# A change to a kernel

A Trainium2 kernel in Tile for eight cores. Each change is traced through the code before it is run; then its result is given, and at the end why.

## The inputs

From the reference program:

~~~python
D_MODEL = 2048
BATCH = 1
SEQ = 1024
DEPTH = 1
HEAD_DIM = 64
N_HEADS_DIL = 12
DIL_PATTERNS = ((128, 1), (512, 4), (2048, 16))
DIL_BLOCK = 128
N_HEADS_GLA = 4
GLA_DK = 128
GLA_DV = 256
GLA_GATE_RANK = 16
GLA_TAU = 16.0
GLA_CHUNK = 64
N_HEADS_MEM = 4
MEM_LEN = 256
REL_BUCKETS = 32
REL_MAX_DIST = 2048
EPS = 1e-6
NEG_INF = -1e30
D_DIL = N_HEADS_DIL * HEAD_DIM
D_GLA_K = N_HEADS_GLA * GLA_DK
D_GLA_V = N_HEADS_GLA * GLA_DV
D_MEM = N_HEADS_MEM * HEAD_DIM
D_MIX = D_DIL + D_GLA_V + D_MEM
IN_SIZES = (D_DIL, D_DIL, D_DIL,
            D_GLA_K, D_GLA_K, D_GLA_V,
            GLA_GATE_RANK,
            D_MEM,
            D_MIX)
D_IN_PROJ = sum(IN_SIZES)
IN_SPLIT_IDX = tuple(int(i) for i in np.cumsum(IN_SIZES)[:-1])
kernel_name = "hybrid_dilated_gla_memory_block"
_drawn_inputs = setup_float32
def setup_float32(seed: int = 0) -> dict:
    key = jax.random.key(0)
    ks = jax.random.split(key, 12)
    nrm = lambda k, shape, s: jax.random.normal(k, shape, jnp.float32) * s
    return {
        "x": nrm(ks[0], (BATCH, SEQ, D_MODEL), 1.0),
        "mem": nrm(ks[1], (BATCH, MEM_LEN, D_MODEL), 1.0),
        "norm_pre_w": 1.0 + nrm(ks[2], (DEPTH, D_MODEL), 0.02),
        "w_in": nrm(ks[3], (DEPTH, D_MODEL, D_IN_PROJ), D_MODEL ** -0.5),
        "rel_bias": nrm(ks[4], (REL_BUCKETS, N_HEADS_DIL), 0.1),
        "w_gla_gate2": nrm(ks[5], (DEPTH, GLA_GATE_RANK, D_GLA_K), GLA_GATE_RANK ** -0.5),
        "b_gla_gate": nrm(ks[6], (DEPTH, D_GLA_K), 0.1),
        "gla_norm_w": 1.0 + nrm(ks[7], (DEPTH, GLA_DV), 0.02),
        "mem_norm_w": 1.0 + nrm(ks[8], (DEPTH, D_MODEL), 0.02),
        "w_mem_kv": nrm(ks[9], (DEPTH, D_MODEL, 2 * D_MEM), D_MODEL ** -0.5),
        "w_out": nrm(ks[10], (DEPTH, D_MIX, D_MODEL), D_MIX ** -0.5),
        "norm_post_w": 1.0 + nrm(ks[11], (DEPTH, D_MODEL), 0.02),
    }
def setup_float32(seed=0):
    import zlib
    import numpy as np
    out = dict(_drawn_inputs(seed))
    spreads = {}
    factors = {'rel_bias': 6.885, 'gla_norm_w': 4.005, 'mem_norm_w': 8.0, 'norm_post_w': 4.111}
    for name, (base, spread) in spreads.items():
        noise = np.random.default_rng([zlib.crc32(name.encode()), seed]).standard_normal(out[name].shape)
        drawn = base * np.exp(spread * noise) if base else spread * noise
        out[name] = __import__('jax').numpy.asarray(drawn.astype(out[name].dtype))
    for name, factor in factors.items():
        out[name] = (out[name] * factor).astype(out[name].dtype)
    return out
def setup_inputs():
    return {k: jnp.asarray(v).astype(jnp.bfloat16) for k, v in setup_float32(0).items()}
~~~

## The kernel

This version passes the check below. Parts that the changes do not touch are left out, as marked.

~~~python
import math
import ml_dtypes
import numpy as np
from concourse import bass, mybir
from concourse.libnrt import (
    TRN2_NUM_CORES_PER_NODE,
    PhysicalAddress,
    get_dma_mask_from_physical,
    logical_to_physical_core_id,
)
from concourse.kernels.custom_comms.operand import DstId, remote_transfer
BF16 = mybir.dt.bfloat16
# ... lines 13 to 15 left out
AX = mybir.AxisListType
# ... lines 17 to 19 left out
NH = 3
# ... lines 21 to 55 left out
        logical_to_physical_core_id(lg, node, trn_type="TRN2")
        for lg in range(TRN2_NUM_CORES_PER_NODE)
    ]
def transfer(arm, rank, mask, sem, src, dst):
    lg = arm.logical - arm.logical % 8 + rank
    base = arm.pa.phys - arm.pa.phys % TRN2_NUM_CORES_PER_NODE
# ... lines 62 to 73 left out
def legal_mask(arm, rank):
    lg = arm.logical - arm.logical % 8 + rank
# ... lines 76 to 87 left out
def kernel(tc, ins, outs):
    nc = tc.nc
    out = outs[0]
    V, S, T, G = nc.vector, nc.scalar, nc.tensor, nc.gpsimd
# ... lines 92 to 94 left out
    d, da = nc.sync.dma_start, nc.scalar.dma_start
    ds = bass.ds
    ident_d = nc.inline_tensor(np.eye(128, dtype=ml_dtypes.bfloat16), name="ident_c")
# ... lines 98 to 111 left out
    with (
        tc.sbuf_pool(name="sb", bufs=1) as sb,
        tc.psum_pool(name="acc", bufs=3) as accp,
        tc.psum_pool(name="tmp", bufs=5) as tmpp,
    ):
        def acc(name, shape=(128, 512), dt=F32):
            return accp.tile(list(shape), dt, name=name, tag="acc")
# ... lines 119 to 135 stand in the diff
        Wq = sb.tile([128, 16, 320], BF16, name="Wq", tag="A", bufs=2)
        Wv = sb.tile([128, 16, 512], BF16, name="Wv", tag="w16")
        Wqk = sb.tile([128, 16, 256], BF16, name="Wqk", tag="Wqk")
        Wg = sb.tile([128, 16, 576], BF16, name="Wg")
        Wm = sb.tile([128, 16, 128], BF16, name="Wm", tag="row", bufs=4)
        xr = [sb.tile([128, 2048], BF16, name=f"xr{t}", tag="row", bufs=4) for t in range(4)]
        def load_v(k0):
            ks = slice(k0, k0 + 8)
            d(out=Wv[:, ks, 0:256], in_=W[:, ks, ds(3328 + 256 * p, 256)])
            d(out=Wv[:, ks, 256:512], in_=W[:, ks, ds(1536 + 192 * p, 256)])
# ... lines 146 to 155 stand in the diff
            d(out=Wk[:, ks, 64:320], in_=W[:, ks, ds(768 + 192 * p, 256)])
            d(out=Wk[:, ks, 0:64], in_=W[:, ks, 4352:4416])
        for k0 in (0, 8):
            ks = slice(k0, k0 + 8)
            d(out=Wq[:, ks, 0:64], in_=W[:, ks, ds(4368 + 64 * p, 64)])
            d(out=Wq[:, ks, 64:320], in_=W[:, ks, ds(192 * p, 256)])
        eps = sb.tile([128, 1], F32, name="eps")
        V.memset(eps[:], EPS)
        onesm = sb.tile([128, 512], BF16, name="onesm")
        G.memset(onesm[:], 1.0)
        reset = sb.tile([128, 512], BF16, name="reset")
        G.memset(reset[:], 1.0)
        G.memset(reset[:, 0:512:64], 0.0)
        vrow = sb.tile([128, 4, 384], BF16, name="vrow")
        vph = sb.tile([128, 4, 384], BF16, name="vph")
        G.memset(vrow[:], 1.0)
        G.memset(vph[:], 1.0)
# ... lines 173 to 206 stand in the diff
        cmask = cst[:, 512:640].unsqueeze(1).to_broadcast([128, 4, 128])
        rt = sb.tile([128, 2], F32, name="rt")
        d(out=rt[:], in_=rt_d[ds(pid, 1), :, :].rearrange("o q c -> (o q) c"))
        g2w = sb.tile([16, 128], BF16, name="g2w")
        da(out=g2w[:], in_=ins["w_gla_gate2"][0])
        mr = []
        for t in range(2):
            mt_ = sb.tile([128, 2048], BF16, name=f"mr{t}", tag="row", bufs=4)
            d(out=mt_[:], in_=mem[0, 128 * t : 128 * t + 128, :])
# ... lines 216 to 223 stand in the diff
            ja = sb.tile([128, 1024], BF16, name=f"ja_{tag}", tag="PT", bufs=2)
            jv = sb.tile([128, 1024], BF16, name=f"jv_{tag}", tag="PT", bufs=2)
            S.activation(out=ja[:], in_=row[:, 0:1024], func=AF.Square, accum_out=ss[:, 0:1])
            V.tensor_tensor_reduce(
                out=jv[:], in0=row[:, 1024:2048], in1=row[:, 1024:2048], scale=1.0, scalar=0.0,
                op0=ALU.mult, op1=ALU.add, accum_out=ss[:, 1:2],
            )
            rstd = sb.tile([128, 2], F32, name=f"rstd_{tag}")
# ... lines 232 to 241 stand in the diff
                for i in range(8):
                    k = 8 * g + i
                    T.transpose(pt[:, i, :], xr[t][:, 128 * k : 128 * k + 128], ident[:])
                if g == 0:
                    V.tensor_tensor(
                        out=xT[:, 0:8, ts_], in0=pt[:], in1=nwb[:, 0:8].unsqueeze(2).to_broadcast([128, 8, 128]), op=ALU.mult
                    )
                else:
                    for i in range(8):
                        S.activation(out=xT[:, 8 + i, ts_], in_=pt[:, i, :], func=AF.Copy, scale=nvec[:, 8 + i : 9 + i])
        gv = sb.tile([128, 4, 256], BF16, name="gv")
        kglr = sb.tile([128, 512], BF16, name="kglr")
        k12 = sb.tile([128, 512], BF16, name="k12")
        qz = [sb.tile([128, 512], BF16, name=f"qz{h}") for h in range(4)]
        qb = [sb.tile([128, 512], BF16, name=f"qb{h}") for h in range(3)]
# ... lines 257 to 262 left out
        krz = sb.tile([128, 2, 4, 128], BF16, name="krz")
        G.memset(krz[64:128, 0], 0.0)
        G.memset(krz[0:64, 1], 0.0)
        rk12 = sb.tile([128, 512], BF16, name="rk12")
        rk0 = sb.tile([128, 512], BF16, name="rk0")
# ... lines 268 to 270 left out
        def mm(o, l, r, k):
            T.matmul(o, l, r, start=(k == 0), stop=(k == 15))
        def full(W_, c0, name):
            ps = acc(name)
# ... lines 275 to 280 stand in the diff
                V.tensor_scalar(
                    out=qb[h][HP[h], :].rearrange("q (b c j) -> q b j c", b=4, c=4),
                    in0=ps[HP[h], :].rearrange("q (b j c) -> q b j c", b=4, c=4),
                    scalar1=0.125, scalar2=None, op0=ALU.mult,
                )
# ... lines 286 to 322 stand in the diff
            J = sb.tile([128, 8], F32, name=f"J{h}", tag="J", bufs=3)
            for c in range(4):
                cs = slice(32 * c, 32 * c + 32)
                V.tensor_tensor(out=J[cs, 0:4], in0=Mn[cs, 0:4], in1=mp[cs, :, 4 + c], op=ALU.min)
                V.tensor_tensor(out=J[cs, 4:8], in0=Mn[cs, 4:8], in1=mp[cs, :, c], op=ALU.min)
            P = sb.tile([128, 8, 256], BF16, name=f"P{h}", tag="P", bufs=2)
# ... lines 329 to 344 stand in the diff
        sg = [sb.tile([128, 512], BF16, name=f"sg{i}") for i in range(4)]
        def finish_head(ob, olo, mi, name):
            rd_ = sb.tile([128, 512], F32, name=f"rd_{name}", tag="rden", bufs=2)
# ... lines 348 to 356 stand in the diff
                i = u % 4
                if u < 4:
                    od = ob[:, 128 * i : 128 * i + 128].rearrange("q (j c) -> q c j", c=4)
                    vs = (rvl[:, hv] if i == 0 else vrow[:, i - 1, hv], vrow[:, i, hv])
                else:
                    od = ob[:, i:512:4]
                    vs = (rvph[:, i, hv], vph[:, i, hv])
                for s_ in range(2):
                    T.matmul(
                        od, vs[s_], PT[:, u, s_, :],
                        start=(u == 1 and s_ == 0), stop=(u == 7 and s_ == 1),
# ... lines 368 to 382 stand in the diff
            shared_outs=[rk12[:], rk0[:], rvph[:], rvl[:], rst[:]],
            sems=3,
            alternate_barrier_sems=True,
        )
        cc = e1.__enter__()
        def pair_send(sem, items):
            for arm in tc.SwitchCoreId([POOL], n=128):
# ... lines 390 to 493 stand in the diff
            else:
# ... lines 495 to 527 stand in the diff
            held(out=wo[:, 4 * j, :], in_=w_out[0, ds(192 * pj + 64, 128), cols])
            held(out=wo[0:64, 4 * j + 1, :], in_=w_out[0, ds(1792 + 64 * pj, 64), cols])
            held(out=wo[64:128, 4 * j + 1, :], in_=w_out[0, ds(192 * pj, 64), cols])
# ... lines 531 to 537 stand in the diff
            T.matmul(ap_[:, sl], kt[:, sl], qt[:, sl], start=True, stop=True, skip_group_check=True)
        at = sb.tile([128, 512], BF16, name="at")
        V.tensor_tensor(
# ... lines 541 to 546 stand in the diff
        sq = [sb.tile([128, 512], BF16, name=f"sq{i}", tag="th", bufs=2) for i in range(2)]
        for i in range(2):
            dv = slice(128 * i, 128 * i + 128)
            for t in range(4):
                sl = slice(128 * t, 128 * t + 128)
                T.matmul(go[i][:, sl], gv[:, t, dv], at[:, sl], start=(t == 0), stop=False, skip_group_check=True)
            for n in range(1, 8):
                sl = slice(64 * n, 64 * n + 64)
# ... lines 555 to 581 stand in the diff
        fin3 = [sb.tile([128, 2048], BF16, name=f"fin3{r}", tag="row", bufs=4) for r in range(2)]
        f0, f1 = (sb.tile([128, 2, 2048], BF16, name=f"fin{t}", tag="A", bufs=2) for t in range(2))
        f2 = sb.tile([128, 2, 2048], BF16, name="fin2", tag="Wqk")
# ... lines 585 to 592 left out
        def quad_send(sem, src, dst, acquire):
            for arm in tc.SwitchCoreId([POOL], n=512):
                me = arm.logical % 8
                peers = {j: 2 * ((me // 2) ^ j) + me % 2 for j in (1, 2, 3)}
                masks = spread(arm, peers.values())
                cc.remote_dma_fused([
                    transfer(arm, k, masks[k], cc.sems[sem], src, dst(j)) for j, k in peers.items()
# ... lines 600 to 616 stand in the diff
        yr = sb.tile([128, 4], F32, name="yr")
        yw = {}
        def yk(t, j, i, first=False, last=False):
            src = (md if i < 2 else mg)[:, i % 2, :] if j == 0 else (rd if i < 2 else rg)[:, j - 1, i % 2, :]
            T.matmul(ys[t][:], src[:, 128 * t : 128 * t + 128], wo[:, 4 * j + i, :], start=first, stop=last)
        def norm_send(t):
            tr = sb.tile([128, 1], F32, name=f"tr{t}", tag="nm", bufs=4)
# ... lines 624 to 642 left out
            jk = sb.tile([128, 512], BF16, name=f"jk{t}", tag="th", bufs=2)
# ... lines 644 to 660 left out
        part(0, DA, last=True)
        finish_rows(0)
        part(1, DA, last=True)
        finish_rows(1)
        part(2, MB)
        part(2, DA, last=True)
        finish_rows(2)
        ys.append(acc("y3"))
        part(3, GL, first=True)
        part(3, MB)
# ... lines 671 to 676 stand in the diff
                for r in range(2):
                    for c in range(2):
                        r0 = 512 * r + 128 * t + 64 * c
                        d(out=out[0, r0 : r0 + 64, :], in_=fin[r][t][64 * c : 64 * c + 64, :])
~~~

## The check

Each version is built for the chip and then run in the instruction-level simulator with its race detector on. The run must end, and the outputs must be finite and agree with the reference within bounds. A version can fail by a data race, a semaphore race, a deadlock, NaN or inf, wrong values, a read of memory that it has not written, or a refusal by the build. The simulator fills memory that was never written with NaN and refuses most reads of bytes that still belong to an earlier tile. Tile gives a tile its slot at its first write; tiles of one tag take their slots in the order in which the code first writes them, while other ready work may be reordered; a deadlock over slots is found when the kernel is built.

## Change 1, to the kernel above

~~~diff
--- before.py
+++ after.py
@@ -119,17 +119,18 @@
         def tmp(shape, dt, name):
             return tmpp.tile(shape, dt, name=name, tag="tmp")
         S.preload_act_table_set("natural_log_exp_and_others")
+        gd = nc.gpsimd.dma_start
+        vecs = sb.tile([35, 128], BF16, name="vecs")
+        gd(out=vecs[0:16, :], in_=ins["norm_pre_w"][0].rearrange("(k p) -> k p", p=128))
+        gd(out=vecs[16:32, :], in_=ins["mem_norm_w"][0].rearrange("(k p) -> k p", p=128))
+        gd(out=vecs[32:34, :], in_=ins["gla_norm_w"][0].rearrange("(k p) -> k p", p=128))
+        gd(out=vecs[34:35, :], in_=ins["b_gla_gate"][:, :])
+        ident = sb.tile([128, 128], BF16, name="ident")
+        da(out=ident[:], in_=ident_d[:, :])
         rb = sb.tile([32, 3], BF16, name="rb")
         da(out=rb[:], in_=ins["rel_bias"][:, :])
         tab = sb.tile([35, 768], BF16, name="tab", tag="rden", bufs=2)
         da(out=tab[:], in_=tab_d[:, :])
-        ident = sb.tile([128, 128], BF16, name="ident")
-        da(out=ident[:], in_=ident_d[:, :])
-        vecs = sb.tile([35, 128], BF16, name="vecs")
-        da(out=vecs[0:16, :], in_=ins["norm_pre_w"][0].rearrange("(k p) -> k p", p=128))
-        da(out=vecs[16:32, :], in_=ins["mem_norm_w"][0].rearrange("(k p) -> k p", p=128))
-        da(out=vecs[32:34, :], in_=ins["gla_norm_w"][0].rearrange("(k p) -> k p", p=128))
-        da(out=vecs[34:35, :], in_=ins["b_gla_gate"][:, :])
         W = w_in[0].rearrange("(k q) c -> q k c", q=128)
         WM = w_mem[0].rearrange("(k q) c -> q k c", q=128)
         Wk = sb.tile([128, 16, 320], BF16, name="Wk", tag="A", bufs=2)
@@ -146,10 +147,10 @@
         def load_x(t):
             d(out=xr[t][:], in_=x[0, 128 * t : 128 * t + 128, :])
         load_x(0)
+        load_x(1)
         load_v(0)
-        load_x(1)
+        load_x(2)
         load_v(8)
-        load_x(2)
         load_x(3)
         for k0 in (0, 8):
             ks = slice(k0, k0 + 8)
@@ -173,34 +174,36 @@
         mvx = sb.tile([128, 2, 128], BF16, name="mvx")
         G.memset(mvx[:], 1.0)
         nvec = sb.tile([128, 35], F32, name="nvec")
-        vp = tmp([128, 35], BF16, "vp")
-        T.transpose(vp[:], vecs[:], ident[0:35, 0:35])
-        V.tensor_copy(out=nvec[:], in_=vp[:])
+        nwb = sb.tile([128, 16], BF16, name="nwb")
         bg = nvec[:, 34:35]
-        nwb = sb.tile([128, 16], BF16, name="nwb")
-        V.tensor_copy(out=nwb[:], in_=nvec[:, 0:16])
+        def columns():
+            vp = tmp([128, 35], BF16, "vp")
+            T.transpose(vp[:], vecs[:], ident[0:35, 0:35])
+            V.tensor_copy(out=nvec[:], in_=vp[:])
+            V.tensor_copy(out=nwb[:], in_=nvec[:, 0:16])
         rbx = sb.tile([35, 3, 32], BF16, name="rbx")
-        V.memset(rbx[:], 1.0)
-        V.tensor_copy(out=rbx[0:32, :, :], in_=rb[:].unsqueeze(2).to_broadcast([32, 3, 32]))
+        G.memset(rbx[:], 1.0)
         bsrc = sb.tile([32, 2, 3, 384], F32, name="bsrc", tag="st")
-        for pt_ in range(2):
-            for h in range(NH):
-                bp = tmp([32, 384], F32, f"bp{pt_}{h}")
-                T.matmul(bp[:], rbx[:, h, :], tab[:, 384 * pt_ : 384 * pt_ + 384], start=True, stop=True)
-                if h == 1:
-                    S.copy(out=bsrc[:, pt_, h, :], in_=bp[:])
-                else:
-                    V.tensor_copy(out=bsrc[:, pt_, h, :], in_=bp[:])
-        pitch = 6 * 384
-        bd = nc.dram_tensor("bias_scratch", [32, pitch], F32, kind="Internal")
-        d(out=bd[:, :], in_=bsrc[:].rearrange("q a b c -> q (a b c)"))
-        base = bd[:, :]
         bias1 = sb.tile([128, 3, 256], F32, name="bias1")
         bias23 = sb.tile([128, 3, 256], F32, name="bias23")
-        for c in range(4):
-            pr = slice(32 * c, 32 * c + 32)
-            d(out=bias1[pr, :, :], in_=bass.AP(base.tensor, 127 - c, [[pitch - 4, 32], [384, 3], [1, 256]]))
-            d(out=bias23[pr, :, :], in_=bass.AP(base.tensor, 3 * 384 + 127 - 32 * c, [[pitch - 1, 32], [384, 3], [1, 256]]))
+        def bias_tiles():
+            V.tensor_copy(out=rbx[0:32, :, :], in_=rb[:].unsqueeze(2).to_broadcast([32, 3, 32]))
+            for pt_ in range(2):
+                for h in range(NH):
+                    bp = tmp([32, 384], F32, f"bp{pt_}{h}")
+                    T.matmul(bp[:], rbx[:, h, :], tab[:, 384 * pt_ : 384 * pt_ + 384], start=True, stop=True)
+                    if h == 1:
+                        S.copy(out=bsrc[:, pt_, h, :], in_=bp[:])
+                    else:
+                        V.tensor_copy(out=bsrc[:, pt_, h, :], in_=bp[:])
+            pitch = 6 * 384
+            bd = nc.dram_tensor("bias_scratch", [32, pitch], F32, kind="Internal")
+            d(out=bd[:, :], in_=bsrc[:].rearrange("q a b c -> q (a b c)"))
+            base = bd[:, :]
+            for c in range(4):
+                pr = slice(32 * c, 32 * c + 32)
+                d(out=bias1[pr, :, :], in_=bass.AP(base.tensor, 127 - c, [[pitch - 4, 32], [384, 3], [1, 256]]))
+                d(out=bias23[pr, :, :], in_=bass.AP(base.tensor, 3 * 384 + 127 - 32 * c, [[pitch - 1, 32], [384, 3], [1, 256]]))
         cst = sb.tile([128, 640], BF16, name="cst")
         d(out=cst[:], in_=cst_d[:, :])
         selt = cst[:, 0:512].rearrange("q (s c) -> q s c", s=4)
@@ -216,8 +219,6 @@
             mr.append(mt_)
         d(out=Wm[:, :, 0:64], in_=WM[:, :, ds(64 * p, 64)])
         d(out=Wm[:, :, 64:128], in_=WM[:, :, ds(256 + 64 * p, 64)])
-        d(out=Wqk[:, :, 0:128], in_=W[:, :, ds(2816 + 128 * p, 128)])
-        d(out=Wqk[:, :, 128:256], in_=W[:, :, ds(2304 + 128 * p, 128)])
         gnw = nvec[:, 32:34]
         def rms_rows(row, tag):
             ss = sb.tile([128, 2], F32, name=f"ss_{tag}")
@@ -232,10 +233,12 @@
             V.tensor_scalar(out=rstd[:, 0:1], in0=ss[:, 1:2], scalar1=1.0 / 2048, scalar2=EPS, op0=ALU.mult, op1=ALU.add)
             S.activation(out=rstd[:, 1:2], in_=ss[:, 0:1], func=AF.Ln, scale=1.0 / 2048, bias=rstd[:, 0:1])
             S.activation(out=rstd[:, 1:2], in_=rstd[:, 1:2], func=AF.Exp, scale=-0.5)
-            V.tensor_scalar(out=row[:], in0=row[:], scalar1=rstd[:, 1:2], scalar2=None, op0=ALU.mult)
+            for c0 in (0, 1024):
+                V.tensor_scalar(
+                    out=row[:, c0 : c0 + 1024], in0=row[:, c0 : c0 + 1024], scalar1=rstd[:, 1:2], scalar2=None, op0=ALU.mult
+                )
         xT = sb.tile([128, 16, 512], BF16, name="xT")
         def xtile(t):
-            rms_rows(xr[t], f"x{t}")
             ts_ = slice(128 * t, 128 * t + 128)
             for g in range(2):
                 pt = tmp([128, 8, 128], BF16, f"xtp{t}{g}")
@@ -275,6 +278,30 @@
             for k in range(16):
                 mm(ps[:], W_[:, k, c0 : c0 + 128], xT[:, k, :], k)
             return ps
+        jobs, due = [], []
+        def job(W_, c0, name, done):
+            ps = []
+            def step(k):
+                if k == 0:
+                    ps.append(acc(name))
+                mm(ps[0][:], W_[:, k, c0 : c0 + 128], xT[:, k, :], k)
+                if k == 15:
+                    done(ps[0])
+            jobs.extend((step, k) for k in range(16))
+        def later(n, fn):
+            due.append([n, fn])
+        def tick():
+            for e in due:
+                e[0] -= 1
+            for e in [e for e in due if e[0] <= 0]:
+                due.remove(e)
+                e[1]()
+        def fill(n):
+            for _ in range(n):
+                if jobs:
+                    step, k = jobs.pop(0)
+                    step(k)
+                tick()
         def qevac(ps, h):
             S.activation(out=qz[h][HP[h], :], in_=ps[HP[h], :], func=AF.Copy, scale=0.125)
             if h < 3:
@@ -286,37 +313,43 @@
         def ph(ap, c):
             return ap[:, c:512:4]
         heads, lg = {}, {}
-        def qk(h):
-            kh, rkh = (kglr, rk0) if h == 0 else (k12, rk12)
+        def qk_begin(h):
             L = sb.tile([128, 8, 256], F32, name=f"L{h}", tag="A", bufs=2)
             M = sb.tile([128, 8], F32, name=f"M{h}", tag="M", bufs=3)
-            for pair in ((1, 2), (3, 0), (4, 5), (6, 7)):
-                lpp = tmp([128, 2, 256], F32, f"lp{h}{pair[0]}")
-                for i, u in enumerate(pair):
-                    lp = lpp[:, i, :]
-                    if u < 4:
-                        lw = qb[h][:, 128 * u : 128 * u + 128]
-                        if u == 0:
-                            T.matmul(lp[:, 0:128], lw, rkh[:, 384:512], start=True, stop=True, skip_group_check=True)
-                            T.matmul(lp[:, 128:256], lw, kh[:, 0:128], start=True, stop=True, skip_group_check=True)
-                        else:
-                            T.matmul(lp, lw, kh[:, 128 * u - 128 : 128 * u + 128], start=True, stop=True, skip_group_check=True)
+            lg[h] = L, M
+        def qk(h, pi):
+            kh, rkh = (kglr, rk0) if h == 0 else (k12, rk12)
+            if pi == 0:
+                qk_begin(h)
+            L, M = lg[h]
+            pair = ((1, 2), (3, 0), (4, 5), (6, 7))[pi]
+            lpp = tmp([128, 2, 256], F32, f"lp{h}{pair[0]}")
+            for i, u in enumerate(pair):
+                lp = lpp[:, i, :]
+                if u < 4:
+                    lw = qb[h][:, 128 * u : 128 * u + 128]
+                    if u == 0:
+                        T.matmul(lp[:, 0:128], lw, rkh[:, 384:512], start=True, stop=True, skip_group_check=True)
+                        T.matmul(lp[:, 128:256], lw, kh[:, 0:128], start=True, stop=True, skip_group_check=True)
                     else:
-                        c = u - 4
-                        lw = ph(qz[h], c)
-                        T.matmul(lp[:, 0:128], lw, ph(rkh, c), start=True, stop=True, skip_group_check=True)
-                        T.matmul(lp[:, 128:256], lw, ph(kh, c), start=True, stop=True, skip_group_check=True)
-                for i, u in enumerate(pair):
-                    bt = bias23[:, h, :] if u > 3 else (bias1m if u == 0 else bias1)[:, h, :]
-                    V.tensor_tensor_reduce(
-                        out=L[:, u, :], in0=lpp[:, i, :], in1=bt, scale=1.0, scalar=-3e38,
-                        op0=ALU.add, op1=ALU.max, accum_out=M[:, u : u + 1],
-                    )
-            lg[h] = L, M
+                        T.matmul(lp, lw, kh[:, 128 * u - 128 : 128 * u + 128], start=True, stop=True, skip_group_check=True)
+                else:
+                    c = u - 4
+                    lw = ph(qz[h], c)
+                    T.matmul(lp[:, 0:128], lw, ph(rkh, c), start=True, stop=True, skip_group_check=True)
+                    T.matmul(lp[:, 128:256], lw, ph(kh, c), start=True, stop=True, skip_group_check=True)
+            for i, u in enumerate(pair):
+                bt = bias23[:, h, :] if u > 3 else (bias1m if u == 0 else bias1)[:, h, :]
+                V.tensor_tensor_reduce(
+                    out=L[:, u, :], in0=lpp[:, i, :], in1=bt, scale=1.0, scalar=-3e38,
+                    op0=ALU.add, op1=ALU.max, accum_out=M[:, u : u + 1],
+                )
+        def maxima(h):
+            Mn = sb.tile([128, 8], BF16, name=f"Mn{h}", tag="Mn", bufs=3)
+            V.tensor_scalar(out=Mn[:], in0=lg[h][1][:], scalar1=-1.0, scalar2=None, op0=ALU.mult)
+            lg[h] += (Mn,)
         def soften(h):
-            L, M = lg[h]
-            Mn = sb.tile([128, 8], BF16, name=f"Mn{h}", tag="Mn", bufs=3)
-            V.tensor_scalar(out=Mn[:], in0=M[:], scalar1=-1.0, scalar2=None, op0=ALU.mult)
+            L, _, Mn = lg[h]
             mp = tmp([128, 4, 8], F32, f"mp{h}")
             for b in range(4):
                 T.matmul(mp[:, b, :], selt[:, b, :], Mn[:], start=True, stop=True, skip_group_check=True)
@@ -329,16 +362,16 @@
             for u in range(8):
                 S.activation(out=P[:, u, :], in_=L[:, u, :], func=AF.Exp, bias=J[:, u : u + 1])
             heads[h] = P
-        def weights(h):
+        pts = {}
+        def weights(h, g):
             P = heads[h]
-            PT = sb.tile([128, 8, 2, 128], BF16, name=f"PT{h}", tag="PTh", bufs=2)
-            for g in range(2):
-                pp = tmp([128, 4, 2, 128], BF16, f"pp{h}{g}")
-                for i in range(4):
-                    for s_ in range(2):
-                        T.transpose(pp[:, i, s_, :], P[:, 4 * g + i, 128 * s_ : 128 * s_ + 128], ident[:])
-                V.tensor_copy(out=PT[:, 4 * g : 4 * g + 4], in_=pp[:])
-            heads[h] = PT
+            if g == 0:
+                pts[h] = sb.tile([128, 8, 2, 128], BF16, name=f"PT{h}", tag="PTh", bufs=2)
+            pp = tmp([128, 4, 2, 128], BF16, f"pp{h}{g}")
+            for i in range(4):
+                for s_ in range(2):
+                    T.transpose(pp[:, i, s_, :], P[:, 4 * g + i, 128 * s_ : 128 * s_ + 128], ident[:])
+            V.tensor_copy(out=pts[h][:, 4 * g : 4 * g + 4], in_=pp[:])
         mg = sb.tile([128, 2, 512], BF16, name="mg")
         md = sb.tile([128, 2, 512], BF16, name="md")
         on = [sb.tile([128, 512], BF16, name=f"on{i}") for i in range(2)]
@@ -348,9 +381,9 @@
             ov, dv = slice(olo, olo + 64), slice(64 - olo, 128 - olo)
             S.activation(out=rd_[ov, :], in_=ob[dv, :], func=AF.Ln)
             S.activation(out=rd_[ov, :], in_=rd_[ov, :], func=AF.Exp, scale=-1.0)
-            V.tensor_tensor(out=on[mi][ov, :], in0=ob[ov, :], in1=rd_[ov, :], op=ALU.mult)
+            later(5, lambda: V.tensor_tensor(out=on[mi][ov, :], in0=ob[ov, :], in1=rd_[ov, :], op=ALU.mult))
         def values(h):
-            PT = heads[h]
+            PT = pts[h]
             ob = tmp([128, 512], F32, f"ob{h}")
             hv = slice(128 * h, 128 * h + 128)
             for u in (1, 2, 3, 0, 4, 5, 6, 7):
@@ -368,15 +401,21 @@
                         skip_group_check=True,
                     )
             finish_head(ob, 0 if h == 1 else 64, 0 if h else 1, f"h{h}")
-        def vtile(t):
-            vb = acc(f"v{t}")
-            for k in range(16):
+        vbs = {}
+        def vpart(t, k0, k1):
+            if k0 == 0:
+                vbs[t] = acc(f"v{t}")
+            vb = vbs[t]
+            for k in range(k0, k1):
                 mm(vb[:, 0:448], xT[:, k, 128 * t : 128 * t + 128], Wv[:, k, 0:448], k)
+        def vout(t):
+            vb = vbs[t]
             V.tensor_copy(out=vrow[:, t, 64:192], in_=vb[:, 256:384])
             V.tensor_copy(out=vrow[:, t, 320:384], in_=vb[:, 384:448])
-            S.copy(out=gv[:, t, :], in_=vb[:, 0:256])
+            last = S.copy(out=gv[:, t, :], in_=vb[:, 0:256])
             d(out=vph[32 * t : 32 * t + 32, :, 64:192], in_=vrow[:, t, 64:192])
             d(out=vph[32 * t : 32 * t + 32, :, 320:384], in_=vrow[:, t, 320:384])
+            return last
         states = sb.tile([128, 8, 256], BF16, name="states")
         e1 = tc.collective(
             replica_groups=[list(range(8))],
@@ -390,104 +429,207 @@
                 mate = (arm.logical % 8) ^ 1
                 cc.remote_dma_fused([transfer(arm, mate, m, cc.sems[sem], a, b) for m, a, b in items])
             cc.wait_inc(cc.sems[sem], 16, acquire=[b for _, _, b in items])
-        for t in range(4):
-            xtile(t)
-            vtile(t)
+        ENG = {mybir.EngineType.PE, mybir.EngineType.DVE, mybir.EngineType.Activation, mybir.EngineType.Pool}
+        order = tc.manual_schedule(engines=ENG)
+        order.__enter__()
+        warm = sb.tile([128, 512], BF16, name="warm", tag="th", bufs=2)
+        V.memset(warm[:], 0.5)
+        wp = tmp([128, 512], F32, "wp")
+        for _ in range(12):
+            T.matmul(wp[:], warm[:, 0:128], warm[:], start=True, stop=True)
+        rms_rows(xr[0], "x0")
+        columns()
+        xtile(0)
+        rms_rows(xr[1], "x1")
+        xtile(1)
+        vpart(0, 0, 8)
+        bias_tiles()
+        vpart(1, 0, 8)
+        rms_rows(xr[2], "x2")
+        xtile(2)
+        vpart(2, 0, 8)
+        vpart(0, 8, 16)
+        rms_rows(xr[3], "x3")
+        vout(0)
+        vpart(1, 8, 16)
+        vout(1)
+        xtile(3)
+        vpart(2, 8, 16)
+        vout(2)
+        vpart(3, 0, 16)
+        v_copy = vout(3)
+        rms_rows(mr[0], "m0")
         wo = sb.tile([128, 16, 512], BF16, name="wo", tag="w16")
         memT = [sb.tile([128, 8, 256], BF16, name=f"memT{i}", tag="row", bufs=4) for i in range(2)]
-        for t in range(2):
-            rms_rows(mr[t], f"m{t}")
-        t3 = full(Wk, 0, "t3")
-        S.copy(out=kglr[:], in_=t3[:])
-        t1 = full(Wk, 128, "t1")
-        key_copy = V.tensor_copy(out=k12[:], in_=t1[:])
-        pair_send(0, [(0x00FF, k12[:], rk12[:]), (0xFF00, kglr[:], rk0[:])])
+        def gf(name):
+            return sb.tile([128, 512], F32, name=name, tag="gf", bufs=4)
+        def keys0(ps):
+            S.copy(out=kglr[:], in_=ps[:])
+        def keys12(ps):
+            nonlocal key_copy
+            key_copy = V.tensor_copy(out=k12[:], in_=ps[:])
+            pair_send(0, [(0x00FF, k12[:], rk12[:]), (0xFF00, kglr[:], rk0[:])])
+        key_copy = None
+        kt, qt, qf = (sb.tile([128, 512], BF16, name=n) for n in ("kt", "qt", "qf"))
+        dks = 128 ** -0.5
+        def queries0(ps):
+            qevac(ps, 0)
+            qevac(ps, 3)
+        def queries12(ps):
+            qevac(ps, 1)
+            qevac(ps, 2)
+        def gla_k(ps):
+            V.tensor_tensor(out=kt[:], in0=ps[:], in1=enb[:], op=ALU.mult)
+        def gla_q(ps):
+            V.scalar_tensor_tensor(out=qt[:], in0=ps[:], scalar=dks, in1=eb[:], op0=ALU.mult, op1=ALU.mult)
+            V.scalar_tensor_tensor(out=qf[:], in0=ps[:], scalar=dks, in1=ef[:], op0=ALU.mult, op1=ALU.mult)
+        def gated(i, then=None):
+            def done(gp):
+                gm = sb.tile([128, 512], BF16, name=f"gm{i}", tag="gm", bufs=2)
+                V.tensor_scalar(out=gm[:], in0=gp[:], scalar1=-60.0, scalar2=None, op0=ALU.max)
+                th = sb.tile([128, 512], F32, name=f"th{i}", tag="gf", bufs=4)
+                tb = sb.tile([128, 512], BF16, name=f"tb{i}", tag="th", bufs=2)
+                def expn():
+                    S.activation(out=th[:], in_=gm[:], func=AF.Exp, scale=-1.0)
+                def logn():
+                    S.activation(out=th[:], in_=th[:], func=AF.Ln, bias=1.0)
+                    later(2, sig)
+                def sig():
+                    S.activation(out=tb[:], in_=th[:], func=AF.Exp, scale=-1.0)
+                    later(3, prod)
+                def prod():
+                    V.tensor_tensor(out=sg[i][:], in0=tb[:], in1=gm[:], op=ALU.mult)
+                    if then:
+                        then()
+                later(2, expn)
+                later(4, logn)
+            return done
+        job(Wk, 0, "t3", keys0)
+        job(Wk, 128, "t1", keys12)
+        job(Wq, 0, "t2", queries0)
+        job(Wq, 128, "t0", queries12)
+        job(Wqk, 0, "gk", gla_k)
+        job(Wqk, 128, "gq", gla_q)
         pair_send(1, [
             (0x0FFF, vph[:].rearrange("q a b -> q (a b)"), rvph[:].rearrange("q a b -> q (a b)")),
             (0xF000, vrow[:, 3, :], rvl[:]),
         ])
-        def held(**kw):
+        def held(after=None, **kw):
             ld = d(**kw)
             tc.add_manual_dep(
-                ld.ins, key_copy.ins.name,
+                ld.ins, (after or key_copy).ins.name,
                 mybir.DependencyInfo(mybir.DependencyClass.Sync, mybir.DependencyReason.DATA),
                 reason="keys first",
             )
+        held(v_copy, out=Wqk[:, :, 0:128], in_=W[:, :, ds(2816 + 128 * p, 128)])
+        held(v_copy, out=Wqk[:, :, 128:256], in_=W[:, :, ds(2304 + 128 * p, 128)])
+        def mem_rows(k4):
+            pt = tmp([128, 4, 256], BF16, f"mtp{k4}")
+            for i in range(4):
+                k = 4 * k4 + i
+                for t in range(2):
+                    T.transpose(pt[:, i, 128 * t : 128 * t + 128], mr[t][:, 128 * k : 128 * k + 128], ident[:])
+            for i in range(4):
+                k = 4 * k4 + i
+                if i % 2:
+                    V.tensor_scalar(out=memT[k // 8][:, k % 8, :], in0=pt[:, i, :], scalar1=nvec[:, 16 + k : 17 + k], scalar2=None, op0=ALU.mult)
+                else:
+                    S.activation(out=memT[k // 8][:, k % 8, :], in_=pt[:, i, :], func=AF.Copy, scale=nvec[:, 16 + k : 17 + k])
+        fill(16)
+        rms_rows(mr[1], "m1")
+        fill(3)
+        zp = tmp([128, 512], F32, "zp")
+        T.matmul(zp[:], g2w[:], kglr[0:16, :], start=True, stop=True)
+        az, la = gf("az"), gf("la")
+        S.activation(out=az[:], in_=zp[:], func=AF.Abs, bias=bg)
+        V.tensor_scalar(out=la[:], in0=zp[:], scalar1=bg, scalar2=0.0, op0=ALU.add, op1=ALU.min)
+        fill(3)
+        S.activation(out=az[:], in_=az[:], func=AF.Exp, scale=-1.0)
+        S.activation(out=az[:], in_=az[:], func=AF.Ln, bias=1.0)
+        mem_rows(0)
+        fill(3)
+        V.tensor_tensor(out=la[:], in0=la[:], in1=az[:], op=ALU.subtract)
+        cb, cf = gf("cb"), gf("cf")
+        mem_rows(1)
+        V.tensor_tensor_scan(out=cb[:], data0=reset[:], data1=la[:], initial=0.0, op0=ALU.mult, op1=ALU.add)
+        fill(4)
+        mem_rows(2)
+        fill(3)
         held(out=Wg[:, :, 320:576], in_=W[:, :, ds(5392 + 256 * p, 256)])
         held(out=Wg[:, :, 64:320], in_=W[:, :, ds(4624 + 192 * p, 256)])
         held(out=Wg[:, :, 0:64], in_=W[:, :, ds(6416 + 64 * p, 64)])
         wpost = sb.tile([128, 512], BF16, name="wpost")
         held(out=wpost[:], in_=ins["norm_post_w"][0:1, ds(512 * p, 512)].to_broadcast([128, 512]))
+        V.tensor_tensor_scan(out=cf[:], data0=onesm[:], data1=la[:], initial=0.0, op0=ALU.mult, op1=ALU.add)
+        eb, enb, ef = (sb.tile([128, 512], BF16, name=n) for n in ("eb", "enb", "ef"))
+        dec = sb.tile([128, 8], F32, name="dec")
+        fill(2)
+        mem_rows(3)
+        S.activation(out=enb[:], in_=cb[:], func=AF.Exp, scale=-1.0 / 16)
+        S.activation(out=eb[:], in_=cb[:], func=AF.Exp, scale=1.0 / 16)
+        S.activation(out=dec[:], in_=cb[:, 63:512:64], func=AF.Exp, scale=1.0 / 16)
+        fill(4)
+        S.activation(out=ef[:], in_=cf[:], func=AF.Exp, scale=1.0 / 16)
         bias1m = sb.tile([128, 3, 256], F32, name="bias1m")
         G.tensor_copy(out=bias1m[:, :, 128:256], in_=bias1[:, :, 128:256])
         V.tensor_scalar(out=bias1m[:, :, 0:128], in0=bias1[:, :, 0:128], scalar1=rt[:, 1:2], scalar2=None, op0=ALU.add)
         V.tensor_scalar(out=bias23[:, :, 0:128], in0=bias23[:, :, 0:128], scalar1=rt[:, 1:2], scalar2=None, op0=ALU.add)
-        def gf(name):
-            return sb.tile([128, 512], F32, name=name, tag="gf", bufs=4)
-        zp = tmp([128, 512], F32, "zp")
-        T.matmul(zp[:], g2w[:], kglr[0:16, :], start=True, stop=True)
-        for k4 in range(4):
-            pt = tmp([128, 4, 256], BF16, f"mtp{k4}")
-            for i in range(4):
-                k = 4 * k4 + i
-                for t in range(2):
-                    T.transpose(pt[:, i, 128 * t : 128 * t + 128], mr[t][:, 128 * k : 128 * k + 128], ident[:])
-                if i % 2:
-                    V.tensor_scalar(out=memT[k // 8][:, k % 8, :], in0=pt[:, i, :], scalar1=nvec[:, 16 + k : 17 + k], scalar2=None, op0=ALU.mult)
-                else:
-                    S.activation(out=memT[k // 8][:, k % 8, :], in_=pt[:, i, :], func=AF.Copy, scale=nvec[:, 16 + k : 17 + k])
         mkv = tmp([128, 256], F32, "mkv")
         for k in range(16):
             mm(mkv[:], Wm[:, k, :], memT[k // 8][:, k % 8, :], k)
+            if k % 4 == 3:
+                fill(1)
         mkvs = sb.tile([128, 256], BF16, name="mkvs")
         V.tensor_copy(out=mkvs[:], in_=mkv[:])
+        fill(3)
         mvp = tmp([128, 2, 64], BF16, "mvp")
         for t in range(2):
             T.transpose(mvp[:, t, :], mkvs[64:128, 128 * t : 128 * t + 128], ident[64:128, 64:128])
         V.tensor_copy(out=mvx[:, :, 0:64], in_=mvp[:])
-        t2 = full(Wq, 0, "t2")
-        qevac(t2, 0)
-        qevac(t2, 3)
-        az, la = gf("az"), gf("la")
-        S.activation(out=az[:], in_=zp[:], func=AF.Abs, bias=bg)
-        V.tensor_scalar(out=la[:], in0=zp[:], scalar1=bg, scalar2=0.0, op0=ALU.add, op1=ALU.min)
-        S.activation(out=az[:], in_=az[:], func=AF.Exp, scale=-1.0)
-        S.activation(out=az[:], in_=az[:], func=AF.Ln, bias=1.0)
-        V.tensor_tensor(out=la[:], in0=la[:], in1=az[:], op=ALU.subtract)
-        cb, cf = gf("cb"), gf("cf")
-        V.tensor_tensor_scan(out=cb[:], data0=reset[:], data1=la[:], initial=0.0, op0=ALU.mult, op1=ALU.add)
-        V.tensor_tensor_scan(out=cf[:], data0=onesm[:], data1=la[:], initial=0.0, op0=ALU.mult, op1=ALU.add)
-        eb, enb, ef = (sb.tile([128, 512], BF16, name=n) for n in ("eb", "enb", "ef"))
-        dec = sb.tile([128, 8], F32, name="dec")
-        S.activation(out=enb[:], in_=cb[:], func=AF.Exp, scale=-1.0 / 16)
-        S.activation(out=eb[:], in_=cb[:], func=AF.Exp, scale=1.0 / 16)
-        S.activation(out=dec[:], in_=cb[:, 63:512:64], func=AF.Exp, scale=1.0 / 16)
-        S.activation(out=ef[:], in_=cf[:], func=AF.Exp, scale=1.0 / 16)
-        t0 = full(Wq, 128, "t0")
-        qevac(t0, 1)
-        qevac(t0, 2)
-        qk(0)
-        gk = full(Wqk, 0, "gk")
-        kt, qt, qf = (sb.tile([128, 512], BF16, name=n) for n in ("kt", "qt", "qf"))
-        V.tensor_tensor(out=kt[:], in0=gk[:], in1=enb[:], op=ALU.mult)
-        krp = tmp([128, 512], BF16, "krp")
+        fill(48 - 16 - 3 - 3 - 3 - 4 - 3 - 2 - 4 - 4 - 3)
+        fill(4)
+        qk(0, 0)
+        fill(3)
+        qk(0, 1)
+        fill(3)
+        qk(0, 2)
+        fill(3)
+        qk(0, 3)
+        fill(3)
+        maxima(0)
+        fill(3)
+        soften(0)
+        fill(2)
+        qk(1, 0)
+        fill(3)
+        qk(1, 1)
+        fill(3)
+        qk(1, 2)
+        fill(3)
+        qk(1, 3)
+        maxima(1)
+        fill(2)
+        krz_copy = tmp([128, 512], BF16, "krp")
+        weights(0, 0)
+        fill(3)
+        soften(1)
+        weights(0, 1)
         for t in range(4):
-            T.transpose(krp[:, 128 * t : 128 * t + 128], kt[:, 128 * t : 128 * t + 128], ident[:])
-        V.tensor_copy(out=krz[0:64, 0].rearrange("q a b -> q (a b)"), in_=krp[0:64, :])
-        S.copy(out=krz[64:128, 1].rearrange("q a b -> q (a b)"), in_=krp[64:128, :])
-        qk(1)
-        gq = full(Wqk, 128, "gq")
-        dks = 128 ** -0.5
-        V.scalar_tensor_tensor(out=qt[:], in0=gq[:], scalar=dks, in1=eb[:], op0=ALU.mult, op1=ALU.mult)
-        V.scalar_tensor_tensor(out=qf[:], in0=gq[:], scalar=dks, in1=ef[:], op0=ALU.mult, op1=ALU.mult)
-        soften(0)
+            T.transpose(krz_copy[:, 128 * t : 128 * t + 128], kt[:, 128 * t : 128 * t + 128], ident[:])
+        V.tensor_copy(out=krz[0:64, 0].rearrange("q a b -> q (a b)"), in_=krz_copy[0:64, :])
+        V.tensor_copy(out=krz[64:128, 1].rearrange("q a b -> q (a b)"), in_=krz_copy[64:128, :])
+        fill(3)
+        job(Wg, 320, "gp2", gated(2))
+        job(Wg, 448, "gp3", gated(3))
         tcur = None
-        for n in range(8):
+        def state(n):
+            nonlocal tcur, up
             t, hf = divmod(n, 2)
             if hf == 0:
                 up = tmp([128, 2, 256], F32, f"u{n}")
+                for hf_ in range(2):
+                    T.matmul(up[:, hf_, :], krz[:, hf_, t, :], gv[:, t, :], start=True, stop=True, skip_group_check=True)
             u = up[:, hf, :]
-            T.matmul(u, krz[:, hf, t, :], gv[:, t, :], start=True, stop=True, skip_group_check=True)
             tn = sb.tile([128, 256], F32, name=f"tn{n}", tag="tn", bufs=3)
             if n == 0:
                 V.tensor_copy(out=tn[:], in_=u)
@@ -495,33 +637,34 @@
                 V.scalar_tensor_tensor(out=tn[:], in0=tcur[:], scalar=dec[:, n - 1 : n], in1=u, op0=ALU.mult, op1=ALU.add)
             S.activation(out=states[:, n, :], in_=tn[:], func=AF.Copy, scale=dec[:, n : n + 1])
             tcur = tn
+        up = None
+        state(0)
+        fill(1)
+        values(0)
+        state(1)
+        fill(2)
+        state(2)
+        state(3)
+        qk(2, 0)
+        fill(2)
+        state(4)
+        qk(2, 1)
+        fill(2)
+        state(5)
+        fill(2)
+        qk(2, 2)
+        state(6)
+        fill(2)
+        state(7)
         pair_send(2, [(0xFFFF, states[:, 7, :], rst[:])])
         e1.__exit__(None, None, None)
-        weights(0)
-        soften(1)
-        qk(2)
-        values(0)
-        weights(1)
+        qk(2, 3)
+        maxima(2)
+        fill(2)
+        weights(1, 0)
+        fill(2)
+        weights(1, 1)
         soften(2)
-        def gate(i, c0):
-            gp = acc(f"gp{i}")
-            for k in range(16):
-                mm(gp[:], Wg[:, k, c0 : c0 + 128], xT[:, k, :], k)
-            gm = sb.tile([128, 512], BF16, name=f"gm{i}", tag="gm", bufs=2)
-            V.tensor_scalar(out=gm[:], in0=gp[:], scalar1=-60.0, scalar2=None, op0=ALU.max)
-            th = sb.tile([128, 512], F32, name=f"th{i}", tag="gf", bufs=4)
-            tb = sb.tile([128, 512], BF16, name=f"tb{i}", tag="th", bufs=2)
-            S.activation(out=th[:], in_=gm[:], func=AF.Exp, scale=-1.0)
-            S.activation(out=th[:], in_=th[:], func=AF.Ln, bias=1.0)
-            S.activation(out=tb[:], in_=th[:], func=AF.Exp, scale=-1.0)
-            V.tensor_tensor(out=sg[i][:], in0=tb[:], in1=gm[:], op=ALU.mult)
-        P = sb.tile([128, 4, 256], BF16, name="Pm", tag="P", bufs=2)
-        for t in range(4):
-            lp = tmp([128, 256], F32, f"lm{t}")
-            T.matmul(lp[:], qz[3][:, 128 * t : 128 * t + 128], mkvs[:], start=True, stop=True)
-            nm = sb.tile([128, 1], F32, name=f"nm{t}", tag="nm", bufs=4)
-            V.tensor_reduce(out=nm[:], in_=lp[:], axis=AX.X, op=ALU.max, negate=True)
-            S.activation(out=P[:, t, :], in_=lp[:], func=AF.Exp, bias=nm[:])
         for j in range(4):
             pj = (p, 3 - (p + 2) % 4, (p + 2) % 4, 3 - p)[j]
             cols = ds(512 * p, 512)
@@ -531,7 +674,17 @@
             held(out=wo[:, 4 * j + 2 : 4 * j + 4, :], in_=w_out[0, ds(768 + 256 * pj, 256), cols].rearrange("(i q) c -> q i c", q=128))
         xres = sb.tile([128, 4, 512], BF16, name="xres", tag="row", bufs=4)
         held(out=xres[:], in_=x[0].rearrange("(t q) c -> q t c", q=128)[:, :, ds(512 * p, 512)])
+        fill(3)
         values(1)
+        P = sb.tile([128, 4, 256], BF16, name="Pm", tag="P", bufs=2)
+        for t in range(4):
+            lp = tmp([128, 256], F32, f"lm{t}")
+            T.matmul(lp[:], qz[3][:, 128 * t : 128 * t + 128], mkvs[:], start=True, stop=True)
+            nm = sb.tile([128, 1], F32, name=f"nm{t}", tag="nm", bufs=4)
+            V.tensor_reduce(out=nm[:], in_=lp[:], axis=AX.X, op=ALU.max, negate=True)
+            S.activation(out=P[:, t, :], in_=lp[:], func=AF.Exp, bias=nm[:])
+            fill(1)
+        job(Wg, 0, "gp1", gated(1))
         ap_ = tmp([128, 512], F32, "ap")
         for t in range(4):
             sl = slice(128 * t, 128 * t + 128)
@@ -541,6 +694,25 @@
             out=at[:].rearrange("q (t c) -> q t c", t=4), in0=ap_[:].rearrange("q (t c) -> q t c", t=4),
             in1=cmask, op=ALU.mult,
         )
+        fill(3)
+        weights(2, 0)
+        fill(3)
+        weights(2, 1)
+        fill(3)
+        values(2)
+        fill(2)
+        pp = tmp([128, 4, 2, 128], BF16, "ppm")
+        for t in range(4):
+            for s_ in range(2):
+                T.transpose(pp[:, t, s_, :], P[:, t, 128 * s_ : 128 * s_ + 128], ident[:])
+        PT = sb.tile([128, 4, 2, 128], BF16, name="PTm", tag="PT", bufs=2)
+        V.tensor_copy(out=PT[:], in_=pp[:])
+        fill(4)
+        ob = tmp([128, 512], F32, "obm")
+        for s_ in range(2):
+            T.matmul(ob[:].rearrange("q (a b) -> q a b", b=128), mvx[:, s_, :], PT[:, :, s_, :], start=(s_ == 0), stop=(s_ == 1))
+        finish_head(ob, 0, 1, "m")
+        fill(1)
         rstm = sb.tile([128, 256], BF16, name="rstm", tag="gm", bufs=2)
         V.tensor_scalar(out=rstm[:], in0=rst[:], scalar1=rt[:, 0:1], scalar2=None, op0=ALU.mult)
         go = [tmp([128, 512], F32, f"go{i}") for i in range(2)]
@@ -555,27 +727,18 @@
                 T.matmul(go[i][:, sl], states[:, n - 1, dv], qt[:, sl], start=False, stop=False, skip_group_check=True)
             T.matmul(go[i][:], rstm[:, dv], qf[:], start=False, stop=True, skip_group_check=True)
             S.activation(out=sq[i][:], in_=go[i][:], func=AF.Square)
+        job(Wg, 128, "gp0", gated(0))
+        fill(4)
         ssp = tmp([128, 512], F32, "ssp")
         for i in range(2):
             T.matmul(ssp[:], onesm[:, 0:128], sq[i][:], start=(i == 0), stop=(i == 1))
         grs = gf("grs")
         S.activation(out=grs[:], in_=ssp[:], func=AF.Ln, scale=1.0 / 256, bias=eps[:])
         S.activation(out=grs[:], in_=grs[:], func=AF.Exp, scale=-0.5)
+        fill(5)
         gn = [sb.tile([128, 512], BF16, name=f"gn{i}", tag=("eb", "enb")[i]) for i in range(2)]
         for i in range(2):
             V.scalar_tensor_tensor(out=gn[i][:], in0=go[i][:], scalar=gnw[:, i : i + 1], in1=grs[:], op0=ALU.mult, op1=ALU.mult)
-        weights(2)
-        values(2)
-        pp = tmp([128, 4, 2, 128], BF16, "ppm")
-        for t in range(4):
-            for s_ in range(2):
-                T.transpose(pp[:, t, s_, :], P[:, t, 128 * s_ : 128 * s_ + 128], ident[:])
-        PT = sb.tile([128, 4, 2, 128], BF16, name="PTm", tag="PT", bufs=2)
-        V.tensor_copy(out=PT[:], in_=pp[:])
-        ob = tmp([128, 512], F32, "obm")
-        for s_ in range(2):
-            T.matmul(ob[:].rearrange("q (a b) -> q a b", b=128), mvx[:, s_, :], PT[:, :, s_, :], start=(s_ == 0), stop=(s_ == 1))
-        finish_head(ob, 0, 1, "m")
         rr = sb.tile([128, 2, 3, 2, 512], BF16, name="rr", tag="st")
         rd, rg = rr[:, 0], rr[:, 1]
         ssr = sb.tile([128, 4, 3], F32, name="ssr")
@@ -600,17 +763,20 @@
                 ])
             cc.wait_inc(cc.sems[sem], 16, acquire=acquire)
         fl = lambda ap: ap.rearrange("q a b -> q (a b)")
-        gate(2, 320)
-        gate(3, 448)
         for i in range(2):
             V.tensor_tensor(out=mg[:, i, :], in0=gn[i][:], in1=sg[2 + i][:], op=ALU.mult)
         quad_send(1, fl(mg[:]), lambda j: fl(rg[:, j - 1]), [rg])
-        gate(1, 0)
-        V.tensor_tensor(out=md[:, 1, :], in0=on[1][:], in1=sg[1][:], op=ALU.mult)
-        quad_send(0, md[:, 1, :], lambda j: rd[:, j - 1, 1, :], [rd[:, :, 1, :]])
-        gate(0, 128)
-        V.tensor_tensor(out=md[:, 0, :], in0=on[0][:], in1=sg[0][:], op=ALU.mult)
-        quad_send(2, md[:, 0, :], lambda j: rd[:, j - 1, 0, :], [rd[:, :, 0, :]])
+        def send_b():
+            V.tensor_tensor(out=md[:, 1, :], in0=on[1][:], in1=sg[1][:], op=ALU.mult)
+            quad_send(0, md[:, 1, :], lambda j: rd[:, j - 1, 1, :], [rd[:, :, 1, :]])
+        def send_a():
+            V.tensor_tensor(out=md[:, 0, :], in0=on[0][:], in1=sg[0][:], op=ALU.mult)
+            quad_send(2, md[:, 0, :], lambda j: rd[:, j - 1, 0, :], [rd[:, :, 0, :]])
+        fill(len(jobs))
+        while due:
+            tick()
+        send_b()
+        send_a()
         ys = [acc(f"y{t}") for t in range(3)]
         yss = sb.tile([128, 4], F32, name="yss")
         yb = sb.tile([128, 4], F32, name="yb")
@@ -671,6 +837,7 @@
         part(3, DA, last=True)
         finish_rows(3)
         norm_send(3)
+        order.__exit__(None, None, None)
         e2.__exit__(None, None, None)
         for t in range(4):
             with tc.If(pid == 0):
~~~

### Trace

1. Diff in order.
 - Setup: `vecs` DMAs move to gpsimd, `ident` loads earlier, x loads are reordered.
 - `columns()` and `bias_tiles()` wrap the `nvec`/`nwb` and `bsrc`/bias work. `Wqk` loads move later. `rms_rows` scales in two halves.
 - `jobs`/`due`/`job`/`later`/`tick`/`fill` are new: matmul steps are queued, with callbacks counted in ticks.
 - `qk` is split by pair, `maxima` is separate, `weights` is split by g, and `finish_head` defers its product by 5 ticks.
 - `vtile` becomes `vpart`/`vout`.
 - The main body is placed under `tc.manual_schedule`, with a warm-up tile (tag `th`) and a new order of keys, sends, memory head, states and heads.
 - `gate` becomes the callback `gated(i)`, which writes `sg[i]` through four deferred stages.
 - `mg` and the quad sends keep their operations, but the gate calls before `mg` are removed. `order.__exit__` is added.

2. Setup moves. Does anything read `nvec`, `nwb` or the biases before they are written? `columns()` runs after `rms_rows(xr[0], "x0")` and before `xtile(0)`, the first reader of `nwb`. `bias_tiles()` runs well before `bias1m` is formed. `rbx` gets 1.0 from `G.memset`, then rows 0 to 31, before its matmuls. GpSimd touches SBUF only here, which is legal. Closed.

3. `held` needs `key_copy`, initially None. It is set by `keys12`, at the end of job t1, the 32nd pop. Fills before `held(out=Wg[:, :, 320:576]...)`: 16+3+3+3+4+3 = 32. The 32nd pop runs t1's `k == 15`, so `key_copy` is an instruction by then. The two earlier calls pass `v_copy`. Closed exactly, with no slack.

4. Order of job outputs. Initial jobs: t3 0–15, t1 16–31, t2 32–47, t0 48–63, gk 64–79, gq 80–95.
 - After 32: 2→34, 4→38, four in the mkv loop→42, 3→45, the expression 48−45=3→48. `queries0` has then run, and `qk(0, 0)` follows at 52.
 - 55, 58, 61, 64: `queries12` runs at 64, before `qk(1, 0)` at 69 (67 after `maxima`, 69 after `soften(0)`).
 - 72, 75, 78, 80: `gla_k` runs at 80, before the transposes of `kt`; `enb` was written near 34. Then 83 and 86.
 These reads all find their writers.

5. Slots of tag `row` (bufs=4). After the xr tiles come mr0, mr1, Wm, memT0 and memT1. Is memT1's first write, in `mem_rows(2)`, stuck while mr0, mr1, Wm and memT0 hold four slots? The mr tiles are released by `mem_rows(3)`'s transposes on TensorE. Between lie t1's last steps and t2's first two. t2's accumulator is the third after v3 and t3's successor t1, and t3 was already evacuated by `S.copy` into `kglr`. mtp3 is the fifth `tmp` tile counting zp and mtp0 to mtp2, and mtp0 and mtp1 are emptied into memT0. TensorE therefore reaches those transposes without the blocked ACT/DVE writes, and the mr slots come free. The order named is per engine, so no cycle is visible.

6. Other tags.
 - `A`: L0 follows Wk (done at 32), L1 follows Wq (done at 64), L2 follows L0 after `soften(0)`.
 - `P`: P2 comes after `weights(0, 1)`, Pm after `weights(1, 1)`.
 - `PTh`: PT2 comes after `values(0)`.
 - `th`: warm ends early; tb2 ends at its product, before sq0 and sq1.
 - `gf`: az, la, cb and cf are all dead before th2.
 No wait on a later release of the same queue appears.

7. Does the pair-send reorder matter? `pair_send(1, ...)` is now traced before `pair_send(0, ...)`, which runs from the callback. All cores run the same order, sources are written earlier, and the semaphore indices stay distinct. No cross-core cycle is visible.

8. Now the gates: is each `sg[i]` written before its reader? Continue counting from 86, where gp2 (96–111) and gp3 (112–127) join.
 - 1→87, 2→89, 2→91, 2→93, 2→95, 2→97 (gq ends at 96, so `qt`, `qf` exist before `ap_`).
 - 2→99 after `maxima(2)`, 2→101 between the `weights(1, ...)` calls, 3→104 before `values(1)`, four in the Pm loop→108.
 - gp1 (128–143) joins; 3→111, 3→114, 3→117, 2→119, 4→123, 1→124.
 - gp0 joins; 4→128; `ssp`; 5→133; then `gn`.
 After 133, the next fill is `fill(len(jobs))`, after `quad_send(1, ...)`. The unprinted lines 585 to 592 are unchanged from a kernel that had no `fill`, so none hides there.

9. gp2 ends on pop 112. `later(2, expn)` and `later(4, logn)` are decremented by that same iteration's tick: expn runs at 113, logn at 115, sig at 117, prod at 120. `sg[2]` is written before `mg`.

10. gp3 ends on pop 128. That tick leaves expn at 1 and logn at 3. Pop 129 runs expn; 130 leaves logn at 1; 131 runs logn, which appends sig with count 2 after the decrement. 132 leaves 1; 133 runs sig, which appends prod with count 3. `fill(5)` ends there. prod, the only line writing `sg[3]` (`out=sg[i][:]`), has not been called.

11. What follows is `V.tensor_tensor(out=mg[:, i, :], in0=gn[i][:], in1=sg[2 + i][:], op=ALU.mult)` for i = 0, 1. With i = 1 it reads `sg[3]`. The product into `sg[3]` is issued three ticks into `fill(len(jobs))`, after this line. `sg` tiles have their own names in a bufs=1 pool and no memset is printed for them. The manual order fixes VectorE to this sequence, and a dependency traced from the earlier read to the later write would only hold the write back. The read meets a tile with no prior writer, on every core.

12. Do the other gates escape it? `sg[1]` and `sg[0]` are read in `send_b()` and `send_a()`, after `fill(len(jobs))` and `while due: tick()`, which drain every callback. `on[1]`'s last product, deferred by 5 at 123, runs with the tick of pop 128. Those close.

13. Weighing: slots, key dependency and sends close on the printed lines. The read of `sg[3]` before its sole write follows from tick counts fixed in Python, hence is certain on every schedule. It is forecast to show as a read of memory never written, either at the tile's missing slot or in the simulator; NaN in `mg` would be only its consequence.

Verdict before the run: it reads memory that it has not written, or goes out of bounds (chance of passing: 4 in 100).

### Result

The version read memory that it had not written, or went out of bounds.

~~~text
concourse.bass_interp.WorkerFailure: Worker process crashed during simulation: 1 (exit code 1), 2 (exit code 1), 5 (exit code 1), 6 (exit code 1)
Worker 1 raised RuntimeError: Attempt to read data for sbuf tensor sg3_208 (id: 61) accessed memory that's uninitialized
(The other workers' errors are in this exception's `raised`, and on stderr.)
~~~

## Trying a fix

Steps 10 and 11 found this: the uninitialized `sg3_208` is `sg[3]`, read by the `mg` product with i = 1. At pop 133 `prod` still needs three ticks. A `fill(3)` directly before that loop supplies them; `send_a` and `send_b` already follow the full drain.

~~~diff
--- before.py
+++ after.py
@@ -764,4 +764,5 @@
             cc.wait_inc(cc.sems[sem], 16, acquire=acquire)
         fl = lambda ap: ap.rearrange("q a b -> q (a b)")
+        fill(3)
         for i in range(2):
             V.tensor_tensor(out=mg[:, i, :], in0=gn[i][:], in1=sg[2 + i][:], op=ALU.mult)
~~~

Pops 134, 135 and 136 take `prod`'s count from 3 to 0, so `sg[3]` is written before `mg` reads it. The pops run steps 5 to 7 of `gp1`, whose accumulator is already open, and claim no new slot. The remaining 24 jobs still drain before `send_b`. The main risk is a second fault behind the first, in the sends or the tail, which the failed run may not have reached. Chance of passing: 87 in 100.

The patched version passed the check.

The run confirms that three more ticks put the product before the `mg` loop, and that no second fault lay behind it in the simulator; the patched version was not run on a chip. The patch cures the fault and keeps the queued jobs and callbacks. It moves three `gp1` steps ahead of the first quad send. The literal 3 holds only for the present counts; raising `fill(5)` to `fill(8)` would supply the same ticks.

## Why change 1 failed

Tile orders accesses as the Python emits them, so a read emitted before the only write of its tile has no earlier writer to wait for. Before the change `gate(3, 448)` emitted the whole gate, product included, ahead of the loop. A chip would be harmed (not run): the Trainium skill's TensorE page gives VectorE a strict FIFO queue, so the multiply would take stale SBUF bytes into `mg`, which `quad_send(1, ...)` sends to three peers.

The trace in hindsight. The forecast was right. Steps 9 to 11 decided it and hold, and the patched version bears out their count: three ticks were enough. Step 8 leans on left-out lines, reasoning that unchanged code cannot call a new `fill`; the pass with exactly `fill(3)` at that place fits. Step 13 left open whether a missing slot or unwritten bytes would be reported; the message says uninitialized memory. The failed version was built and reached the simulator, which settles the slot doubts of steps 5 and 6; the pass of the patched version settles the send order of step 7 for the simulator.

To carry over. When straight-line work becomes callbacks released by a step count, add up the steps to each consumer and add the whole chain of delays after the last matmul, since a consumer emitted before its producer gets no dependency on that producer from Tile.
